# A change to a kernel

A Trainium2 kernel in Tile. Each change is traced through the code before it is run; then its result is given, and at the end why.

## The inputs

From the reference program:

~~~python
D_MODEL = 2048
BATCH = 1
SEQ = 256
DEPTH = 2
DIFF_HEADS = 8
DIFF_HD = 64
DIFF_VD = 2 * DIFF_HD
DIFF_W = DIFF_HEADS * DIFF_VD
Q_BLOCK = 128
ROPE_THETA = 10000.0
LRU_W = 512
LRU_BLOCKS = 8
LRU_BD = LRU_W // LRU_BLOCKS
CONV_W = 4
LRU_C = 8.0
GLA_HEADS = 4
GLA_DK = 64
GLA_DV = 128
GLA_KW = GLA_HEADS * GLA_DK
GLA_VW = GLA_HEADS * GLA_DV
GLA_RANK = 16
GLA_NORMALIZER = 16.0
GLA_CHUNK = 64
D_MIX = DIFF_W + LRU_W + GLA_VW
IN_SIZES = (DIFF_HEADS * 2 * DIFF_HD, DIFF_HEADS * 2 * DIFF_HD, DIFF_W,
            LRU_W, LRU_W,
            GLA_KW, GLA_KW, GLA_VW, GLA_VW, GLA_RANK)
N_IN = sum(IN_SIZES)
D_FF = -(-8 * D_MODEL // (3 * 256)) * 256
NORM_EPS = 1e-6
kernel_name = 'hybrid_diffattn_rglru_gla_parallel_heads'
_first_inputs = setup_inputs
_narrow_inputs = setup_inputs
~~~

The reference program's inputs, by name, type and shape:

~~~text
x: float32 [1, 256, 2048]
pre_mix_norm: float32 [2, 2048]
post_mix_norm: float32 [2, 2048]
pre_ffn_norm: float32 [2, 2048]
post_ffn_norm: float32 [2, 2048]
w_in: float32 [2, 2048, 5648]
w_out: float32 [2, 2048, 2048]
lambda_q1: float32 [2, 64]
lambda_k1: float32 [2, 64]
lambda_q2: float32 [2, 64]
lambda_k2: float32 [2, 64]
diff_subln: float32 [2, 128]
conv_w: float32 [2, 4, 512]
conv_b: float32 [2, 512]
w_rgate: float32 [2, 8, 64, 64]
b_rgate: float32 [2, 512]
w_igate: float32 [2, 8, 64, 64]
b_igate: float32 [2, 512]
lru_lambda: float32 [2, 512]
w_gla_gate_up: float32 [2, 16, 256]
b_gla_gate: float32 [2, 256]
gla_norm: float32 [2, 128]
w_ffn_gate: float32 [2, 2048, 5632]
w_ffn_up: float32 [2, 2048, 5632]
w_ffn_down: float32 [2, 5632, 2048]
~~~

## The kernel

This version passes the check below. Parts that the changes do not touch are left out, as marked.

~~~python
import math
from collections import Counter
from contextlib import ExitStack
import concourse.bass as bass
import concourse.tile as tile
from concourse import mybir
from concourse._compat import with_exitstack
from concourse.masks import make_identity
F32 = mybir.dt.float32
F32R = mybir.dt.float32r
BF16 = mybir.dt.bfloat16
I32 = mybir.dt.int32
U32 = mybir.dt.uint32
AF = mybir.ActivationFunctionType
ALU = mybir.AluOpType
AX = mybir.AxisListType
P = 128
S = 256
NT = 2
D = 2048
DC = D // P
F = 5632
DEPTH = 2
EPS = 1e-6
NEG = -1e30
NV = 136
V_PREMIX, V_PREFFN, V_CONVW, V_CONVB, V_BR, V_BI, V_LAM, V_BG, V_GN, V_SUB = (
    0, 32, 64, 96, 104, 112, 120, 128, 132, 134)
B_Q, B_K, B_V = ((0, 512), (512, 512)), ((1024, 512), (1536, 512)), ((2048, 512), (2560, 512))
B_LG, B_LX, B_QK, B_GV, B_GO0, B_GO1 = (3072, 512), (3584, 512), (4096, 512), (4608, 512), (5120, 264), (5384, 264)
IN_ORDER = (B_Q[0], B_K[0], B_V[0], B_Q[1], B_K[1], B_V[1], B_LX, B_QK, B_GO0, B_GO1, B_GV, B_LG)
OUT_CHUNKS = (0, 1, 2, 3, 4, 5, 6, 7, 12, 13, 14, 15, 8, 9, 10, 11)
FFN_PARTS = ((0, 4), (4, 8), (8, 11))
NRAW = 4
NHI = 10
LOOK = 8
SKEW = 6
W_X = 20.0
X_AT = 4
W_NORM = (3.2, 4.5)
W_NB = 1.0
class Lane:
    def __init__(self):
        self.clk, self.jobs, self.free, self.done, self.use = 0.0, [], {}, {}, Counter()
    def add(self, rank, gen):
        job = [rank, gen, 0.0, None, 0.0, None]
        self.jobs.append(job)
        self._next(job)
    def _next(self, job):
        try:
            wait, job[3], job[4], job[5] = next(job[1])
            job[2] = self.clk + wait
        except StopIteration:
            self.jobs.remove(job)
    def _at(self, job):
        if job[5] is not None and not job[5]():
            return math.inf
        return max(job[2], self.free.get(job[3], 0.0))
    def _run(self, job):
        if job[3] is not None:
            self.free[job[3]] = self.clk + job[4]
        self._next(job)
    def tick(self, n=2):
        for _ in range(n):
            ready = [j for j in self.jobs if self._at(j) <= self.clk]
            if ready:
                self._run(min(ready, key=lambda j: j[0]))
    def idle(self):
        self.clk += 0.1
        self.tick()
    def require(self, *names):
        while not all(self.done.get(n) for n in names):
            job = min(self.jobs, key=self._at)
            assert self._at(job) < math.inf, [(j[0], j[1].__name__, j[1].gi_frame.f_lineno, j[3]) for j in self.jobs]
            self.clk = max(self.clk, self._at(job))
            self._run(job)
    def has(self, *names):
        return lambda: all(self.done.get(n) for n in names)
HELD = math.inf
class Engine:
    def __init__(self, lane, engine, fixed, per):
        self.lane, self.engine, self.fixed, self.per, self.free = lane, engine, fixed, per, 0.0
    def __getattr__(self, name):
        def issue(*args, **kwargs):
            out = kwargs.get("out", args[0] if args else None)
            start = max(self.free, self.lane.clk)
            self.free = start + self.fixed + self.per * math.prod(out.shape[1:])
            return getattr(self.engine, name)(*args, **kwargs)
        return issue
    def through(self, lag=0.25, tag=None, hold=0.0, cond=None):
        return (max(0.0, self.free - self.lane.clk) + lag, tag, hold, cond)
NOW = (0.0, None, 0.0, None)
def after(us):
    return (us, None, 0.0, None)
@with_exitstack
def tile_hybrid_trunk(ctx, tc, x, xT, w_in, w_out, w_gate, w_up, w_down, post_norms, lams,
                      vecs, wbd, w_gup, ropes, out):
    nc = tc.nc
    PS = bass.MemoryType.PSUM
    lane = Lane()
    done = lane.done
    dve, act = Engine(lane, nc.vector, 0.13, 1.05e-3), Engine(lane, nc.scalar, 0.12, 0.83e-3)
    ctx.enter_context(tc.manual_schedule())
    cst = ctx.enter_context(tc.tile_pool(name="cst", bufs=1))
    pw = ctx.enter_context(tc.tile_pool(name="pw", bufs=1))
    pm = ctx.enter_context(tc.tile_pool(name="pm", bufs=1))
    pt = ctx.enter_context(tc.tile_pool(name="pt", bufs=4))
    pp = ctx.enter_context(tc.tile_pool(name="pp", bufs=1, space=PS))
    vec = cst.tile([P, NV], F32, tag="vec", name="vec")
    nc.sync.dma_start(out=vec, in_=vecs)
    xs = [cst.tile([P, D], F32, tag=f"x{t}", name=f"x{t}") for t in range(NT)]
    rope = cst.tile([P, 2, NT, 64], F32, tag="rope", name="rope")
    ident = cst.tile([P, P], F32, tag="ident", name="ident")
    make_identity(nc, ident)
    ident_b = cst.tile([P, P], BF16, tag="identb", name="ident_b")
    nc.gpsimd.tensor_copy(ident_b, ident)
    cmask = cst.tile([P, P], BF16, tag="cmask", name="cmask")
    nc.gpsimd.memset(cmask, 0.0)
    nc.gpsimd.affine_select(out=cmask, in_=cmask, compare_op=ALU.is_ge, fill=NEG, base=0,
                            pattern=[[-1, P]], channel_multiplier=1)
    keep_f = pt.tile([P, 512], F32, tag="junk", name="keep_f", bufs=1)[:, :P]
    nc.gpsimd.memset(keep_f, 1.0)
    nc.gpsimd.affine_select(out=keep_f, in_=keep_f, compare_op=ALU.is_ge, fill=0.0, base=0,
                            pattern=[[1, P]], channel_multiplier=-1)
    nc.gpsimd.memset(keep_f[0:64, 64:128], 0.0)
    keep = cst.tile([P, P], U32, tag="keep", name="keep")
    nc.gpsimd.tensor_copy(keep, keep_f)
    cont = cst.tile([P, S], F32, tag="cont", name="cont")
    nc.gpsimd.memset(cont, 1.0)
    nc.gpsimd.memset(cont.rearrange("p (c j) -> p c j", j=64)[:, :, 0:1], 0.0)
    def vcol(base, l, n, i):
        j = base + l * n + i
        return vec[:, j:j + 1]
    blocks = []
    for l in range(DEPTH):
        blocks += [(w_in[l][:, n0:n0 + n], range(DC)) for n0, n in IN_ORDER]
        cols = [slice(b * 512, (b + 1) * 512) for b in range(4)]
        blocks += [(w_out[l][:, c], OUT_CHUNKS) for c in cols]
        for f0, f1 in FFN_PARTS:
# ... lines 140 to 143 left out
    for src, chunks in blocks:
        starts.append(2 * len(pieces))
        pieces += [(src, chunks[i]) for i in range(0, len(chunks), 2)]
    raws, parts_of = [], []
    before_load, before_split = {}, {}
    def load():
        src, c = pieces[len(raws)]
        before_load.pop(len(raws), lambda: None)()
        n = src.shape[1]
        raw = pw.tile([P, 2, 512], F32, tag="raw", name="raw", bufs=NRAW)[:, :, :n]
        nc.sync.dma_start(out=raw, in_=src[c * P:(c + 2) * P, :].rearrange("(c p) n -> p c n", p=P))
        raws.append(raw)
    def split():
        j = len(parts_of)
# ... lines 158 to 162 left out
        hi = pw.tile([P, 512], F32R, tag="hi", name="hi", bufs=NHI)[:, :n]
        lo = pw.tile([P, 512], F32R, tag="lo", name="lo", bufs=NHI)[:, :n]
        act.copy(hi, r)
        dve.free = max(dve.free, act.free)
        dve.tensor_tensor(out=lo, in0=r, in1=hi.bitcast(F32), op=ALU.subtract)
        parts_of.append((hi, lo))
        if j % 2 and len(raws) < len(pieces):
            load()
    def feed(upto):
        while len(parts_of) < min(upto, 2 * len(pieces)):
            split()
    turn = [0]
    def block(ah, al, nm, evac, skew=0, need=None, fresh=False):
        src, chunks = blocks[turn[0]]
        base = starts[turn[0]]
        turn[0] += 1
        n = src.shape[1]
        acc = [pp.tile([P, 512], F32, tag="acc", name=nm, bufs=4)[:, :n] for _ in range(NT)]
        last = len(chunks) - 1
        at = [0, 0]
        def unit(t):
            i = at[t]
            c = chunks[i]
            if need is not None:
                lane.require(need(c))
            feed(base + i + 1)
            hi, lo = parts_of[base + i]
            sl = slice(t * P, (t + 1) * P)
            nc.tensor.matmul(acc[t], ah[:, c, sl], hi, start=(i == 0), stop=False)
            nc.tensor.matmul(acc[t], ah[:, c, sl], lo, start=False, stop=False)
            nc.tensor.matmul(acc[t], al[:, c, sl], hi, start=False, stop=(i == last))
            lane.clk += 3 * (n / 2400 + 0.0025)
            at[t] += 1
            if i == last:
                evac(t, acc[t])
            if n == 512 or i % 2:
                lane.tick()
            feed(base + min(at) + LOOK)
        if not fresh:
            for step in range(len(chunks) + skew):
                for t in range(NT):
                    if 0 <= step - skew * t <= last:
                        unit(t)
            return
        while min(at) <= last:
            able = [t for t in range(NT) if at[t] <= last and at[0] - at[1] < (LOOK if t == 0 else 99)
                    and done.get(("h", t, at[t]), math.inf) <= lane.clk]
            if able:
                unit(min(able, key=lambda t: at[t]))
            else:
                lane.idle()
    def rsqrt(y, ss, n, inv, pre=None):
        v = pt.tile([P, n], F32, tag=f"rs_v{n}", name="rs_v", bufs=2)
        if pre is None:
            dve.tensor_scalar(v, ss, inv, EPS, op0=ALU.mult, op1=ALU.add)
        else:
            dve.scalar_tensor_tensor(out=v, in0=ss, scalar=inv, in1=pre,
                                           op0=ALU.mult, op1=ALU.mult)
            yield NOW
            dve.tensor_scalar(v, v, EPS, None, op0=ALU.add)
        yield NOW
        i1 = pt.tile([P, n], I32, tag=f"rs_i{n}", name="rs_i", bufs=2)
        dve.tensor_scalar(i1, v.bitcast(I32), 1, None, op0=ALU.logical_shift_right)
        yield NOW
        dve.tensor_scalar(y.bitcast(I32), i1, -1, 0x5F3759DF, op0=ALU.mult, op1=ALU.add)
        q = pt.tile([P, n], F32, tag=f"rs_q{n}", name="rs_q", bufs=2)
        for _ in range(3):
# ... lines 230 to 237 left out
        yield NOW
    def split_scaled(hi, lo, src, scale):
        if scale is None:
            act.copy(hi, src)
            dve.tensor_tensor(out=lo, in0=src, in1=hi.bitcast(F32), op=ALU.subtract)
        else:
            act.activation(hi, src, AF.Copy, scale=scale)
            dve.scalar_tensor_tensor(out=lo, in0=src, scalar=scale, in1=hi.bitcast(F32),
                                           op0=ALU.mult, op1=ALU.subtract)
    def turned(src, tag, name):
        if tag == "sc":
            tp = pp.tile([P, 2, 512], F32, tag="sc", name=name, bufs=1)[:, 0, :]
        else:
            tp = pp.tile([P, 512], F32, tag=tag, name=name, bufs=1)
        tp = tp.rearrange("p (c t) -> p c t", c=4)
        for c in range(4):
            nc.tensor.transpose(tp[:, c, :], src[:, c * P:(c + 1) * P], ident)
        lane.clk += 0.44
        return tp
    def parts(name):
        return pm.tile([P, DC, S], F32R, tag="big", name=name, bufs=5)
    def s4(name):
        return pm.tile([P, 4, S], F32, tag="s4", name=name, bufs=NS4)
    def wide(name, tag="rp"):
        return pm.tile([P, 512], F32, tag=tag, name=name, bufs={"rp": 3, "e": 2, "on": 1}[tag])
    def token_scale(sc):
        ss = pt.tile([P, NT, 4], F32, tag="ssx", name="ssx", bufs=2)
        for b in range(4):
            for t in range(NT):
                junk = pt.tile([P, 512], F32, tag="junk", name="junk", bufs=1)
                act.activation(junk, xs[t][:, b * 512:(b + 1) * 512], AF.Square,
                                     accum_out=ss[:, t, b:b + 1])
                yield NOW
        s1 = pt.tile([P, NT], F32, tag="ss2", name="ss2", bufs=2)
        dve.tensor_reduce(out=s1, in_=ss, axis=AX.X, op=ALU.add)
        yield NOW
        yield from rsqrt(sc, s1, NT, 1.0 / D)
        done["scale"] = done.get("scale", 0) + 1
    n_scales = [0]
    def new_scale():
        n_scales[0] += 1
        sc = pt.tile([P, NT], F32, tag="scale", name="scale", bufs=2)
        return sc, [sc[:, t:t + 1] for t in range(NT)]
    def scale_known():
        while done.get("scale", 0) < n_scales[0]:
            lane.idle()
    def load_gain(i, sl):
        g = pm.tile([P, 512], F32, tag="gain", name="gain")
        nc.gpsimd.dma_start(out=g, in_=post_norms[i:i + 1, sl].to_broadcast([P, 512]))
        return g
    def boundary(t, mw, ssb, gain0, hh, hl):
        s1 = pt.tile([P, 1], F32, tag="ss1", name="ss1")
        dve.tensor_reduce(out=s1, in_=ssb[t], axis=AX.X, op=ALU.add)
        dve.tensor_scalar(s1, s1, 1.0 / D, EPS, op0=ALU.mult, op1=ALU.add)
        act.sqrt(s1, s1)
        r = pt.tile([P, 1], F32, tag="rpost", name="rpost")
        dve.reciprocal(r, s1)
        def add(b):
            sl = slice(b * 512, (b + 1) * 512)
            dve.scalar_tensor_tensor(out=xs[t][:, sl], in0=mw[:, t, sl], scalar=r,
                                           in1=xs[t][:, sl], op0=ALU.mult, op1=ALU.add)
            if gain0 is None:
                (nc.scalar if b % 2 else nc.sync).dma_start(out=out[t * P:(t + 1) * P, sl], in_=xs[t][:, sl])
        if gain0 is None:
            for b in range(4):
                add(b)
            return
        add(0)
        add(1)
        for b, tag in enumerate(("tr", "o", "sc", "tr")):
            yield (W_NORM[t] if b == 0 else W_NB), tag, 1.6, None
            tp = turned(xs[t][:, b * 512:(b + 1) * 512], tag, name="tpx")
            for c in range(4):
                cc, ts = 4 * b + c, slice(t * P, (t + 1) * P)
                split_scaled(hh[:, cc, ts], hl[:, cc, ts], tp[:, c, :],
                             vec[:, gain0 + cc:gain0 + cc + 1])
                done["h", t, cc] = lane.clk + 0.8 + 0.3 * c
            if b < 2:
                add(b + 2)
    def finish(b, mw, ssb, gain, nxt, add=False):
        sl = slice(b * 512, (b + 1) * 512)
        def evac(t, acc):
            m = mw[:, t, sl]
            if add:
                dve.tensor_tensor(out=m, in0=m, in1=acc, op=ALU.add)
                acc = m
            junk = pt.tile([P, 512], F32, tag="junk", name="junk", bufs=1)
            act.activation(junk, acc, AF.Square, accum_out=ssb[t][:, b:b + 1])
            dve.tensor_tensor(out=m, in0=acc, in1=gain, op=ALU.mult)
            if b == 2 and t == 1:
                w = pt.tile([P, 1], F32, tag="warm", name="warm", bufs=1)
                act.sqrt(w, ssb[1][:, 2:3])
            if b == 3:
                lane.add(-2 + t, boundary(t, mw, ssb, *nxt))
        return evac
    def next_norm(gain0):
        for k in [k for k in done if k[0] == "h"]:
            del done[k]
        return [gain0, parts("hh"), parts("hl")]
    hh, hl = parts("hh"), parts("hl")
    xts = {}
    def load_xT(p):
        xts[p] = pm.tile([P, 2, S], F32, tag="s4", name="xt", bufs=NS4)
        nc.sync.dma_start(out=xts[p], in_=xT[2 * p * P:(2 * p + 2) * P, :].rearrange("(c p) t -> p c t", p=P))
    def split_xT(p):
        for c in range(2):
            cc = 2 * p + c
            split_scaled(hh[:, cc, :], hl[:, cc, :], xts[p][:, c, :], vec[:, V_PREMIX + cc:V_PREMIX + cc + 1])
    def load_x(p):
        t, sl = p % 2, slice(p // 2 * 512, p // 2 * 512 + 512)
        nc.sync.dma_start(out=xs[t][:, sl], in_=x[t * P:(t + 1) * P, sl])
        if p == 0:
            nc.sync.dma_start(out=rope, in_=ropes)
    for p in range(DC // 2):
        before_load[p] = lambda p=p: (load_xT(p), p >= X_AT and load_x(p - X_AT))
        before_split[2 * p] = lambda p=p: split_xT(p)
        if p >= DC // 2 - X_AT:
            before_load[X_AT + p] = lambda p=p: load_x(p)
    for _ in range(NRAW):
        load()
    for l in range(DEPTH):
# ... lines 359 to 361 left out
        nlam = pt.tile([P, 1], F32, tag="nlam", name="nlam", bufs=2)
        subw = pt.tile([P, 1], F32, tag="subw", name="subw", bufs=2)
        sp4 = pt.tile([P, 4], F32, tag="sp4", name="sp4", bufs=2)
        nbg = pt.tile([P, 2], F32, tag="nbg", name="nbg", bufs=2)
        wg = pm.tile([P, 2, 4, P], F32, tag="wbd", name="wg")
        wgu = pm.tile([16, S], F32, tag="wgu", name="wgu")
        def small_parameters():
# ... lines 369 to 374 left out
            lsum = pt.tile([P, 2], F32, tag="lsum", name="lsum", bufs=1)
            yield NOW
            dve.tensor_reduce(out=lsum, in_=lamt[:, 4:6], axis=AX.X, op=ALU.add)
            yield after(1.0)
            lexp = pt.tile([P, 2], F32, tag="lexp", name="lexp", bufs=1)
            act.activation(lexp, lsum, AF.Exp)
            ay = pt.tile([P, 4], F32, tag="l4", name="ay", bufs=5)
            lv = vec[:, V_LAM + 4 * l:V_LAM + 4 * l + 4]
            act.activation(ay, lv, AF.Abs)
            act.activation(ay, ay, AF.Exp, scale=-1.0)
            yield after(2.0)
            dve.tensor_scalar(nlam, lexp[:, 1:2], lexp[:, 0:1], -lam_init,
                                    op0=ALU.subtract, op1=ALU.add)
            dve.tensor_scalar(subw, vcol(V_SUB, l, 1, 0), 1.0 - lam_init, None, op0=ALU.mult)
            dve.tensor_scalar(nbg, vec[:, V_BG + 2 * l:V_BG + 2 * l + 2], -1.0, None, op0=ALU.mult)
            az, az2, apoly = (pt.tile([P, 4], F32, tag="l4", name="az", bufs=5) for _ in range(3))
            dve.tensor_scalar(az, ay, 2.0, None, op0=ALU.add)
# ... lines 392 to 403 left out
            dve.scalar_tensor_tensor(out=apoly, in0=apoly, scalar=1.0, in1=az,
                                           op0=ALU.add, op1=ALU.mult)
            dve.tensor_scalar(sp4, lv, -1.0, 0.0, op0=ALU.mult, op1=ALU.max)
            yield NOW
            dve.scalar_tensor_tensor(out=sp4, in0=apoly, scalar=2.0, in1=sp4,
                                           op0=ALU.mult, op1=ALU.add)
            yield NOW
            dve.tensor_scalar(sp4, sp4, 4.0, None, op0=ALU.mult)
            done[l, "small"] = True
        def each(rank, early, rest, *args):
            made = [None, None]
            def evac(t, acc):
                if t == 0:
                    scale_known()
                made[t] = early(t, acc)
                if t == 1 and rest is not None:
                    lane.add(rank, rest(made, *args))
            return evac
        def rotate(t, acc):
            a3 = acc.rearrange("p (g d) -> p g d", d=64)
# ... lines 424 to 427 left out
            for h in range(2):
                so, si = slice(32 * h, 32 * h + 32), slice(32 * (1 - h), 32 * (1 - h) + 32)
                sin = rope[:, 1, t:t + 1, so].to_broadcast([P, 8, 32])
                dve.scalar_tensor_tensor(out=t2[:, :, so], in0=a3[:, :, si], scalar=s2[t],
                                               in1=sin, op0=ALU.mult, op1=ALU.mult)
            dve.tensor_tensor(out=t1, in0=t1, in1=t2, op=ALU.add)
            return t1.rearrange("p g d -> p (g d)")
        def ready(made, name):
            done[name] = True
            yield NOW
        def rotated(made, o, scale, name):
            for t in range(NT):
                yield dve.through(0.25, "tr", 1.0) if t == 0 else act.through(0.0, "tr", 1.0)
                tp = turned(made[t], "tr", name="tpq")
                act.mul(o[:, :, t * P:(t + 1) * P], tp, scale)
            done[name] = True
        def scaled(func, dst=None):
            def early(t, acc):
                o = wide("sb") if dst is None else dst(t)
                act.activation(o, acc, func, scale=s2[t])
                return o
            return early
        def attention(g, qt, qT, kT, v):
            nk = (qt + 1) * P
            rsum = pt.tile([P, 4, 2], F32, tag="rsum", name="rsum")
            ssq = pt.tile([P, 4], F32, tag="ssq", name="ssq")
            po = []
            def head(h):
                prev = (l, g, qt, h - 1) if h else (l, g, 0, 3) if qt else (l, g - 1, 1, 3)
                yield 0.3, None, 0.0, lane.has((l, "q", g), (l, "k", g), (l, "v", g), (l, "small"), (prev, "s"))
                yield 0.0, "sc", HELD, lambda: lane.use["e"] < 2
                done[(l, g, qt, h), "s"] = True
                lane.use["e"] += 1
                sps = pp.tile([P, 2, 512], F32, tag="sc", name="sps", bufs=1)
                for m in range(2):
                    r0 = slice(64 * m, 64 * m + 64)
                    nc.tensor.matmul(sps[:, m, :nk], qT[r0, h, qt * P:(qt + 1) * P],
                                     kT[r0, h, :nk], start=True, stop=False)
                    nc.tensor.matmul(sps[:, m, qt * P:nk], ident_b, cmask, start=False, stop=True)
                lane.clk += 0.55 if qt == 0 else 0.98
                yield after(0.3)
                nm = pt.tile([P, 2], F32, tag="nm", name="nm")
                dve.tensor_reduce(out=nm, in_=sps[:, :, :nk], axis=AX.X, op=ALU.max, negate=True)
                yield dve.through()
                e = wide("e", "e").rearrange("p (m k) -> p m k", m=2)
                esum = pt.tile([P, 2], F32, tag="esum", name="esum")
                for m in range(2):
                    act.activation(e[:, m, :nk], sps[:, m, :nk], AF.Exp, bias=nm[:, m:m + 1],
                                         accum_out=esum[:, m:m + 1])
                lane.free["sc"] = act.free + W_SC
                yield act.through()
                dve.reciprocal(rsum[:, h, :], esum)
                yield NOW
                ncf = pt.tile([P, 1], F32, tag="ncf", name="ncf")
# ... lines 482 to 488 left out
                tp = pp.tile([P, 2, P], F32, tag="tr", name="tpa", bufs=1)
# ... lines 490 to 493 left out
                aT = pt.tile([P, 2, P], F32, tag="aT", name="aT", bufs=2)
# ... lines 495 to 497 left out
                if h == 0:
                    po.append(pp.tile([P, 4, P], F32, tag="o", name="po", bufs=1))
# ... lines 500 to 506 left out
                junk = pt.tile([P, 512], F32, tag="junk", name="junk", bufs=1)[:, :P]
# ... lines 508 to 510 left out
            def norm():
                yield 0.0, None, 0.0, lane.has(*(((l, g, qt, h), "end") for h in range(4)))
                r0sq = pt.tile([P, 4], F32, tag="r0sq", name="r0sq", bufs=2)
                dve.tensor_tensor(out=r0sq, in0=rsum[:, :, 0], in1=rsum[:, :, 0], op=ALU.mult)
                rr = pt.tile([P, 4], F32, tag="rr", name="rr", bufs=2)
# ... lines 516 to 532 left out
        def lru_x(made, tiles):
            lru = tiles["lru"] = pm.tile([P, 4, 4, S], F32, tag="big", name="lru", bufs=5)
# ... lines 535 to 552 left out
            for gi, gate in enumerate((tau, ig)):
                for c2 in range(2):
                    yield dve.through(0.25, "sc", HELD, lane.has((l, "small")))
                    ps = pp.tile([P, 2, 512], F32, tag="sc", name="psg", bufs=1)
# ... lines 557 to 590 left out
        def lru_g(made, tiles):
            for t in range(NT):
                yield act.through(0.25, "tr", 2.0, lane.has((l, "hs")))
                hs = tiles["hs"]
                tp = turned(made[t], "tr", name="tp_lg")
                sl = slice(t * P, (t + 1) * P)
                dve.tensor_tensor(out=hs[:, :, sl], in0=hs[:, :, sl], in1=tp, op=ALU.mult)
                yield dve.through()
                split_scaled(yh[:, 8:12, sl], yl[:, 8:12, sl], hs[:, :, sl], None)
                done[l, "lru", t] = True
        def gla_qk(made, tiles):
            yield act.through(0.25, None, 0.0, lane.has((l, "y", 0, 1)))
            qkT = tiles["qkT"] = s4("qkT")
            for t in range(NT):
                yield act.through(0.0, "tr", 1.0)
                tp = turned(made[t], "tr", name="tp_gqk")
                act.copy(qkT[:, :, t * P:(t + 1) * P], tp)
                lane.free["tr"] = act.free + W_TR
            done[l, "qkT"] = True
        def gla_gates(made, tiles):
            lr = tiles["lr"]
            yield act.through(0.25, "tr", 1.2)
            tpl = pp.tile([16, NT, P], F32, tag="tr", name="tpl", bufs=1)
# ... lines 614 to 616 left out
            lrT = pt.tile([16, NT, P], F32, tag="lrT", name="lrT", bufs=1)
            act.copy(lrT, tpl)
            yield act.through(0.25, "sc", HELD, lane.has((l, "small"), (l, "qkT")))
            pz = pp.tile([P, 2, 512], F32, tag="sc", name="pz", bufs=1)
# ... lines 621 to 641 left out
            nlast = pt.tile([P, 2, 4], F32, tag="nlast", name="nlast", bufs=1)
# ... lines 643 to 645 left out
            dec = tiles["dec"] = pt.tile([P, 2, 4], F32, tag="dec", name="dec", bufs=1)
# ... lines 647 to 674 left out
            for t in range(NT):
                yield dve.through(0.25, "sc", HELD)
                ps = pp.tile([P, 2, 512], F32, tag="sc", name="psa", bufs=1)
                for h in range(4):
                    r0, a, sl = slice(64 * (h % 2), 64 * (h % 2) + 64), h // 2, slice(t * P, (t + 1) * P)
                    nc.tensor.matmul(ps[:, h % 2, a * P:(a + 1) * P], enb[r0, a, sl], eb[r0, a, sl],
                                     start=True, stop=True)
                lane.clk += 0.87
                yield after(0.3)
                for h in range(4):
                    dve.copy_predicated(att[:, t, h, :], keep, ps[:, h % 2, h // 2 * P:(h // 2 + 1) * P])
                lane.free["sc"] = dve.free + W_SC
            yield 0.3, "tr", 1.5, None
            tpk = pp.tile([P, NT, 2, P], F32, tag="tr", name="tpk", bufs=1)
            for t in range(NT):
                for a in range(2):
                    nc.tensor.transpose(tpk[:, t, a, :], ekd[:, a, t * P:(t + 1) * P], ident)
            lane.clk += 0.44
            act.copy(kn, tpk)
            done[l, "kn"] = True
        def gla_out(made, tiles):
            vg, sgo = tiles["vg"], tiles["sgo"]
            st = [None]
            for c in range(3):
                yield dve.through(0.25, "tr", HELD, lane.has((l, "kn")))
                kn, dec, eb, att = (tiles[k] for k in ("kn", "dec", "eb", "att"))
                rk, t = slice(64 * (c % 2), 64 * (c % 2) + 64), c // 2
                pk = pp.tile([P, 2, P], F32, tag="tr", name="pk", bufs=1)
                for h in range(4):
                    r0, a = slice(64 * (h % 2), 64 * (h % 2) + 64), h // 2
                    nc.tensor.matmul(pk[r0, a, :], kn[rk, t, a, r0], vg[rk, t, h * P:(h + 1) * P],
                                     start=True, stop=True)
                lane.clk += 0.87
                yield after(0.3)
                sn = tiles["states"][c]
                if c == 0:
                    dve.tensor_copy(sn, pk)
                else:
                    for a in range(2):
                        dve.scalar_tensor_tensor(out=sn[:, a, :], in0=st[-1][:, a, :],
                                                       scalar=dec[:, a, c:c + 1], in1=pk[:, a, :],
                                                       op0=ALU.mult, op1=ALU.add)
                lane.free["tr"] = dve.free + W_TR
                st.append(sn)
            for t in range(NT):
                yield dve.through(0.25, "sc", HELD, lambda: lane.use["e"] < 2)
                pb = pp.tile([P, 2, 512], F32, tag="sc", name="pog", bufs=1)
                po = [pb[:, h % 2, h // 2 * P:(h // 2 + 1) * P] for h in range(4)]
                for h in range(4):
                    r0, a = slice(64 * (h % 2), 64 * (h % 2) + 64), h // 2
                    vh = vg[:, t, h * P:(h + 1) * P]
                    for m in ((slice(0, 64), slice(64, P)) if t == 0 else (slice(0, P),)):
                        nc.tensor.matmul(po[h][m], att[:, t, h, m], vh, start=True,
                                         stop=(t == 0 and m.start == 0))
                        for c in (2 * t, 2 * t + 1):
                            ro = slice(64 * (c % 2), 64 * (c % 2) + 64)
                            if c > 0 and m.start <= ro.start < m.stop:
                                nc.tensor.matmul(po[h][ro], eb[r0, a, 64 * c:64 * c + 64], st[c][r0, a, :],
                                                 start=False, stop=True)
                lane.use["e"] += 1
                lane.clk += 1.9 if t == 1 else 2.2
                yield after(0.4)
                ssq = pt.tile([P, 4], F32, tag="ssq", name="ssq")
                for h in range(4):
                    junk = pt.tile([P, 512], F32, tag="junk", name="junk", bufs=1)[:, :P]
# ... lines 740 to 742 left out
                rr = pt.tile([P, 4], F32, tag="rr", name="rr", bufs=2)
# ... lines 744 to 746 left out
                for h in range(4):
                    dve.scalar_tensor_tensor(out=on[:, h * P:(h + 1) * P], in0=po[h], scalar=rr[:, h:h + 1],
                                                   in1=sgo[:, t, h * P:(h + 1) * P], op0=ALU.mult, op1=ALU.mult)
                lane.free["sc"] = dve.free
                yield dve.through(0.25, "tr", 2.0)
                tp = turned(on, "tr", name="tpog")
                lane.use["e"] -= 1
                sl = slice(t * P, (t + 1) * P)
                split_scaled(yh[:, 12:16, sl], yl[:, 12:16, sl], tp, vcol(V_GN, l, 1, 0))
            done[l, "gla"] = True
        def in_block(evac, n0, fresh=False):
            block(hh, hl, f"in{n0}", evac, fresh=fresh)
        if l == 0:
            lane.add(1, chain(after(W_X), token_scale(sc)))
        else:
            lane.add(1, chain((0.0, None, 0.0, lane.has(("h", 1, DC - 1))), token_scale(sc)))
        tiles = {}
        for g in range(2):
            qT, kT, v = s4("qT"), s4("kT"), s4("v")
            v = v.rearrange("p a b -> p (a b)").rearrange("p (t n) -> p t n", t=NT)
            if l == 0 and g == 0:
                held = []
                in_block(lambda t, acc: held.append(acc), B_Q[0][0])
                ev = each(0, rotate, rotated, qT, 0.125, (l, "q", g))
                kv = each(0, rotate, rotated, kT, 1.0, (l, "k", g))
                lane.add(6, small_parameters())
                def held_back():
                    yield 0.0, None, 0.0, lambda: "scale" in done
                    ev(0, held[0])
                    yield after(2.0)
                    ev(1, held[1])
                    done["held"] = True
                def late(t, acc):
                    lane.require("held")
                    kv(t, acc)
                lane.add(1, held_back())
                in_block(late, B_K[0][0])
            else:
                in_block(each(0, rotate, rotated, qT, 0.125, (l, "q", g)), B_Q[g][0], fresh=(g == 0))
                if g == 0:
                    lane.add(6, small_parameters())
                in_block(each(0, rotate, rotated, kT, 1.0, (l, "k", g)), B_K[g][0])
            in_block(each(0, scaled(AF.Copy, lambda t: v[:, t, :]), ready, (l, "v", g)), B_V[g][0])
            if g == 0:
                yh, yl = parts("yh"), parts("yl")
            for qt in range(NT):
                attention(g, qt, qT, kT, v)
        in_block(each(4, scaled(AF.Copy), lru_x, tiles), B_LX[0])
        def qk(t, acc):
            lane.require((l, "xp"))
            return scaled(AF.Copy)(t, acc)
        def lg(t, acc):
            lane.require((l, "cum"))
            return scaled(AF.Gelu_apprx_tanh)(t, acc)
        in_block(each(1, qk, gla_qk, tiles), B_QK[0])
        def rows(name, *needs):
            if name not in tiles:
                lane.require(*needs)
                tiles[name] = s4(name).rearrange("p a b -> p (a b)").rearrange("p (t n) -> p t n", t=NT)
            return tiles[name]
        lr = tiles["lr"] = pt.tile([P, NT, 16], F32, tag="lr", name="lr", bufs=1)
        def low_rank(t, acc):
            act.activation(lr[:, t, :], acc[:, 248:264], AF.Copy, scale=s2[t])
            act.activation(tiles["sgo"][:, t, 264:512], acc[:, 0:248], AF.Silu, scale=s2[t])
        in_block(each(3, scaled(AF.Silu, lambda t: rows("sgo", (l, "y", 0, 1))[:, t, 0:264]), None), B_GO0[0])
        in_block(each(3, low_rank, gla_gates, tiles), B_GO1[0])
        in_block(each(3, scaled(AF.Copy, lambda t: rows("vg", (l, "y", 1, 1), (l, "xc"))[:, t, :]), gla_out, tiles), B_GV[0])
        in_block(each(2, lg, lru_g, tiles), B_LG[0])
        def y_ready(c):
            if c < 8:
                return (l, "y", c // 4, 1)
            return (l, "lru", 1) if c < 12 else (l, "gla")
        mw = pm.tile([P, NT, D], F32, tag="big", name="mw", bufs=5)
        ssb = [pt.tile([P, 4], F32, tag="ssb", name="ssb") for _ in range(NT)]
        nxt = None
        for b in range(4):
            gain = load_gain(2 * l, slice(b * 512, (b + 1) * 512))
            if b == 3:
                nxt = next_norm(V_PREFFN + 16 * l)
            block(yh, yl, f"op{b}", finish(b, mw, ssb, gain, nxt), SKEW if b == 3 else 0, need=y_ready)
        hh, hl = nxt[1:]
        sf, s2f = new_scale()
        lane.add(1, chain((0.0, None, 0.0, lane.has(("h", 1, DC - 1))), token_scale(sf)))
        mw = pm.tile([P, NT, D], F32, tag="big", name="mw", bufs=5)
        ssb = [pt.tile([P, 4], F32, tag="ssb", name="ssb") for _ in range(NT)]
        for part, (f0, f1) in enumerate(FFN_PARTS):
            uh, ul = parts("uh"), parts("ul")
            for f in range(f0, f1):
                sg = [None, None]
                def gate(t, acc):
                    if t == 0:
                        scale_known()
                    sg[t] = wide("sg", ("rp", "e")[f % 2])
                    act.activation(sg[t], acc, AF.Silu, scale=s2f[t])
                def up(t, acc):
                    dve.scalar_tensor_tensor(out=sg[t], in0=acc, scalar=s2f[t], in1=sg[t],
                                                   op0=ALU.mult, op1=ALU.mult)
                    if t == 1:
                        lane.add(0, hidden(f - f0, f, sg, uh, ul))
                def hidden(c4, f, sg, uh, ul):
                    for t in range(NT):
                        tag = "tr" if t == 0 else "o"
                        yield (dve.through(0.25, tag, 2.0) if t == 0 else (0.0, tag, 2.0, None))
                        tp = turned(sg[t], tag, name="tpu")
                        split_scaled(uh[:, 4 * c4:4 * c4 + 4, t * P:(t + 1) * P],
                                     ul[:, 4 * c4:4 * c4 + 4, t * P:(t + 1) * P], tp, None)
                    done[l, "hid", f] = True
                block(hh, hl, "gate", gate, fresh=(f == 0))
                block(hh, hl, "up", up)
            for b in range(4):
                sl = slice(b * 512, (b + 1) * 512)
                def keep_rows(t, acc):
                    m = mw[:, t, sl]
                    if part == 0:
                        dve.tensor_copy(m, acc)
                    else:
                        dve.tensor_tensor(out=m, in0=m, in1=acc, op=ALU.add)
                evac = keep_rows
                if part == len(FFN_PARTS) - 1:
                    gain = load_gain(2 * l + 1, sl)
                    if b == 3:
                        nxt = [None, None, None] if l + 1 == DEPTH else next_norm(V_PREMIX + 16 * (l + 1))
                    evac = finish(b, mw, ssb, gain, nxt, add=True)
                block(uh, ul, "down", evac, SKEW if part == len(FFN_PARTS) - 1 and b == 3 else 0,
                      need=lambda c: (l, "hid", f0 + c // 4))
        hh, hl = nxt[1:]
def chain(first, job):
    yield first
    yield from job
NS4 = 6
W_SC = 0.0
W_TR = 0.0
W_SM = 0.25
W_AT = 0.25
def kernel(**inputs):
# ... lines 882 to 885 left out
    L = DEPTH
    def cols(v, per):
        return v.reshape(L * per, P).T
    vecs = np.concatenate([
        cols(a["pre_mix_norm"], 16), cols(a["pre_ffn_norm"], 16), cols(a["conv_w"], 16),
        cols(a["conv_b"], 4), cols(a["b_rgate"], 4), cols(a["b_igate"], 4), cols(a["lru_lambda"], 4),
        cols(a["b_gla_gate"], 2), cols(a["gla_norm"], 1), cols(a["diff_subln"], 1)], axis=1)
    wbd = np.zeros((L, P, 2, 4, P), np.float32)
    for gi, name in enumerate(("w_rgate", "w_igate")):
        w = a[name].reshape(L, 4, 2, 64, 64)
        for j in range(2):
            wbd[:, 64 * j:64 * j + 64, gi, :, 64 * j:64 * j + 64] = w[:, :, j].transpose(0, 2, 1, 3)
    lams = np.stack([a["lambda_q1"], a["lambda_k1"], a["lambda_q2"], a["lambda_k2"]], axis=1)
    post = np.stack([a["post_mix_norm"], a["post_ffn_norm"]], axis=1).reshape(2 * L, D)
    inv = (np.float32(10000.0) ** (-np.arange(0, 64, 2, dtype=np.float32) / np.float32(64))).astype(np.float32)
    ang = np.arange(S, dtype=np.float32)[:, None] * inv[None, :]
# ... lines 902 to 912 left out
    for name, v in host.items():
        arrays[f"in_{name}_dram"] = v
        args.append(nc.dram_tensor(f"in_{name}_dram", v.shape, mybir.dt.from_np(v.dtype), kind="ExternalInput").ap())
    args.append(nc.dram_tensor("out_0_dram", (S, D), F32, kind="ExternalOutput").ap())
    with tile.TileContext(nc) as tc:
        tile_hybrid_trunk(tc, *args)
    r = run_bass_kernel_spmd(nc, [arrays], core_ids=[0])
    return r.results[0]["out_0_dram"].reshape(1, S, D)
~~~

## The check

Each version is built for the chip and then run in the instruction-level simulator with its race detector on. The run must end, and the outputs must be finite and agree with the reference within bounds. A version can fail by a data race, a semaphore race, a deadlock, NaN or inf, wrong values, a read of memory that it has not written, or a refusal by the build. The simulator fills memory that was never written with NaN and refuses most reads of bytes that still belong to an earlier tile. Tile gives a tile its slot at its first write; tiles of one tag take their slots in the order in which the code first writes them, while other ready work may be reordered; a deadlock over slots is found when the kernel is built.

## Change 1, to the kernel above

~~~diff
--- before.py
+++ after.py
@@ -37,8 +37,10 @@
 SKEW = 6
 W_X = 20.0
 X_AT = 4
-W_NORM = (3.2, 4.5)
-W_NB = 1.0
+W_NORM = 0.25
+LOOK_F = 4
+LOOK_S = 9
+TAIL = 4
 class Lane:
     def __init__(self):
         self.clk, self.jobs, self.free, self.done, self.use = 0.0, [], {}, {}, Counter()
@@ -197,7 +199,12 @@
                 evac(t, acc[t])
             if n == 512 or i % 2:
                 lane.tick()
-            feed(base + min(at) + LOOK)
+            if skew:
+                feed(base + min(min(at) + LOOK_S, last + 1 + TAIL))
+            elif fresh and ("h", 1, 7) not in done:
+                feed(base + at[0] + LOOK_F)
+            else:
+                feed(base + min(at) + LOOK)
         if not fresh:
             for step in range(len(chunks) + skew):
                 for t in range(NT):
@@ -285,17 +292,20 @@
         g = pm.tile([P, 512], F32, tag="gain", name="gain")
         nc.gpsimd.dma_start(out=g, in_=post_norms[i:i + 1, sl].to_broadcast([P, 512]))
         return g
-    def boundary(t, mw, ssb, gain0, hh, hl):
+    def boundary(t, rows, mw, ssb, gain, gain0, hh, hl):
         s1 = pt.tile([P, 1], F32, tag="ss1", name="ss1")
-        dve.tensor_reduce(out=s1, in_=ssb[t], axis=AX.X, op=ALU.add)
-        dve.tensor_scalar(s1, s1, 1.0 / D, EPS, op0=ALU.mult, op1=ALU.add)
+        dve.free = max(dve.free, act.free)
+        dve.tensor_scalar(s1, ssb[t][:, 3:4], 1.0 / D, ssb[t][:, 4:5], op0=ALU.mult, op1=ALU.add)
         act.sqrt(s1, s1)
+        dve.tensor_tensor(out=mw[:, t, 3 * 512:], in0=rows, in1=gain, op=ALU.mult)
         r = pt.tile([P, 1], F32, tag="rpost", name="rpost")
         dve.reciprocal(r, s1)
+        ready = []
         def add(b):
             sl = slice(b * 512, (b + 1) * 512)
             dve.scalar_tensor_tensor(out=xs[t][:, sl], in0=mw[:, t, sl], scalar=r,
-                                           in1=xs[t][:, sl], op0=ALU.mult, op1=ALU.add)
+                                     in1=xs[t][:, sl], op0=ALU.mult, op1=ALU.add)
+            ready.append(dve.free)
             if gain0 is None:
                 (nc.scalar if b % 2 else nc.sync).dma_start(out=out[t * P:(t + 1) * P, sl], in_=xs[t][:, sl])
         if gain0 is None:
@@ -305,13 +315,18 @@
         add(0)
         add(1)
         for b, tag in enumerate(("tr", "o", "sc", "tr")):
-            yield (W_NORM[t] if b == 0 else W_NB), tag, 1.6, None
+            yield (ready[b] - lane.clk + W_NORM, tag, HELD, None)
             tp = turned(xs[t][:, b * 512:(b + 1) * 512], tag, name="tpx")
-            for c in range(4):
-                cc, ts = 4 * b + c, slice(t * P, (t + 1) * P)
-                split_scaled(hh[:, cc, ts], hl[:, cc, ts], tp[:, c, :],
-                             vec[:, gain0 + cc:gain0 + cc + 1])
-                done["h", t, cc] = lane.clk + 0.8 + 0.3 * c
+            ts = slice(t * P, (t + 1) * P)
+            for cc in range(4 * b, 4 * b + 4):
+                act.activation(hh[:, cc, ts], tp[:, cc % 4, :], AF.Copy, scale=vec[:, gain0 + cc:gain0 + cc + 1])
+            dve.free = max(dve.free, act.free)
+            for cc in range(4 * b, 4 * b + 4):
+                dve.scalar_tensor_tensor(out=hl[:, cc, ts], in0=tp[:, cc % 4, :],
+                                         scalar=vec[:, gain0 + cc:gain0 + cc + 1],
+                                         in1=hh[:, cc, ts].bitcast(F32), op0=ALU.mult, op1=ALU.subtract)
+                done["h", t, cc] = dve.free
+            lane.free[tag] = dve.free
             if b < 2:
                 add(b + 2)
     def finish(b, mw, ssb, gain, nxt, add=False):
@@ -320,15 +335,21 @@
             m = mw[:, t, sl]
             if add:
                 dve.tensor_tensor(out=m, in0=m, in1=acc, op=ALU.add)
+                act.free = max(act.free, dve.free)
                 acc = m
             junk = pt.tile([P, 512], F32, tag="junk", name="junk", bufs=1)
             act.activation(junk, acc, AF.Square, accum_out=ssb[t][:, b:b + 1])
+            if b == 3:
+                lane.add(-2 + t, boundary(t, acc, mw, ssb, gain, *nxt))
+                return
             dve.tensor_tensor(out=m, in0=acc, in1=gain, op=ALU.mult)
-            if b == 2 and t == 1:
-                w = pt.tile([P, 1], F32, tag="warm", name="warm", bufs=1)
-                act.sqrt(w, ssb[1][:, 2:3])
-            if b == 3:
-                lane.add(-2 + t, boundary(t, mw, ssb, *nxt))
+            if b == 2:
+                rest = ssb[t][:, 4:5]
+                dve.tensor_reduce(out=rest, in_=ssb[t][:, 0:3], axis=AX.X, op=ALU.add)
+                dve.tensor_scalar(rest, rest, 1.0 / D, EPS, op0=ALU.mult, op1=ALU.add)
+                if t == 1:
+                    w = pt.tile([P, 1], F32, tag="warm", name="warm", bufs=1)
+                    act.sqrt(w, rest)
         return evac
     def next_norm(gain0):
         for k in [k for k in done if k[0] == "h"]:
@@ -817,7 +838,7 @@
                 return (l, "y", c // 4, 1)
             return (l, "lru", 1) if c < 12 else (l, "gla")
         mw = pm.tile([P, NT, D], F32, tag="big", name="mw", bufs=5)
-        ssb = [pt.tile([P, 4], F32, tag="ssb", name="ssb") for _ in range(NT)]
+        ssb = [pt.tile([P, 5], F32, tag="ssb", name="ssb") for _ in range(NT)]
         nxt = None
         for b in range(4):
             gain = load_gain(2 * l, slice(b * 512, (b + 1) * 512))
@@ -828,7 +849,7 @@
         sf, s2f = new_scale()
         lane.add(1, chain((0.0, None, 0.0, lane.has(("h", 1, DC - 1))), token_scale(sf)))
         mw = pm.tile([P, NT, D], F32, tag="big", name="mw", bufs=5)
-        ssb = [pt.tile([P, 4], F32, tag="ssb", name="ssb") for _ in range(NT)]
+        ssb = [pt.tile([P, 5], F32, tag="ssb", name="ssb") for _ in range(NT)]
         for part, (f0, f1) in enumerate(FFN_PARTS):
             uh, ul = parts("uh"), parts("ul")
             for f in range(f0, f1):
~~~

### Trace

**Step 1. Hunks in order.**
- Constants: `W_NORM = 0.25`, `LOOK_F = 4`, `LOOK_S = 9` and `TAIL = 4` arrive; `W_NB` goes.
- `unit`: the look-ahead feed of tags `hi` and `lo` (10 slots each) gets three branches.
- `boundary`: new arguments `rows` and `gain`. It reads `ssb` columns 3 and 4, multiplies the last column block by the gain itself, holds PSUM tags `tr`, `o`, `sc`, `tr` with HELD, and groups four ACT writes of `hh` before four DVE writes of `hl`.
- `finish`: b = 3 goes straight to `boundary`; b = 2 fills column 4.
- Two `ssb` allocations grow from `[P, 4]` to `[P, 5]`.

**Step 2. Is column 4 written before `boundary` reads it?** `finish` with b = 0, 1, 2 writes columns 0 to 2 through `accum_out`. At b = 2, `tensor_reduce(out=rest, in_=ssb[t][:, 0:3])` writes column 4, followed by the scale and EPS. At b = 3 the Square writes column 3 before `lane.add`. The sum is s3/D + (s0+s1+s2)/D + EPS, the same quantity as before. The operand `ssb[t][:, 4:5]` is a [P, 1] fp32 scalar, which the Trainium skill's VectorE page allows.

**Step 3. Is `mw` block 3 written before `add(3)`?** `tensor_tensor(out=mw[:, t, 3 * 512:], in0=rows, in1=gain)` runs inside the first `next` that `Lane.add` makes. For `add=True`, `rows` is `m`, so the operation is elementwise in place, after the Square has read it. For the mixer, `rows` is `acc`, the only PSUM input of that operation. `add(3)` comes later. Values hold.

**Step 4. HELD tags.** `_run` sets `free[tag]` to infinity, then `_next` runs the body, which ends in `lane.free[tag] = dve.free` before the next yield. The tag becomes finite again. No Python-level starvation arises, but the time at which the tag frees is now the modelled end of DVE work.

**Step 5. The skewed feed.** `min(min(at) + LOOK_S, last + 1 + TAIL)` is at most min(at)+9, within 10 slots. At the block's end `parts_of` stands at next base + 4.

**Step 6. The fresh feed.** `feed(base + at[0] + LOOK_F)` counts from tile row 0, while a `hi` slot frees only after the matmuls of both rows. Part k shares a slot with part k-10. With at[1] = 0 and at[0] = 7 the call is `feed(base + 11)`. It issues part 10, whose slot is still owed to part 0's `unit(1)`. The guard allows this: `at[0] - at[1] < (LOOK if t == 0 else 99)` lets row 0 advance to 8. The old call never went beyond min(at)+8. Question: has row 1's first `hh` write been issued by then?

**Step 7. Clock run for the first FFN gate block.** One 512-wide unit costs 3·(0.2133+0.0025) = 0.65. Let T0 = 0 be row 0's evac in the skewed block. Seven row-1 units follow (i = 9 to 15), 4.53 in all, plus two `turned` calls at 0.44: row 1's evac is near 5.4. A 512-wide DVE operation costs 0.67, a 128-wide one 0.264, a one-column one 0.13.

DVE for row 0: it starts after the Square at 0.545. Scalar, gain product, reciprocal, add(0) and add(1) give ready[0] = 2.14 and ready[1] = 2.81. Two splits (feed 19 and 20) bring 4.15. b = 0 ends at 5.2, add(2) at 5.9, b = 1 at 6.9, add(3) at 7.6. The keys `h,0,0..7` then lie between 4.4 and 6.9.

Row 1's `boundary` takes DVE to 9.9, with its ready[0] near 9.2.

**Step 8. Fresh block trips, from clock 5.4.**
- at[0] = 1: clock 6.05, feed 5, DVE 10.5.
- at[0] = 2: 6.7. The tick issues row 0's b = 2 on `sc` (ready[2]+0.25 = 6.1), clock 7.14, DVE 11.6; feed 6 gives 12.3.
- at[0] = 3: 7.8, feed 7, DVE 12.9.
- at[0] = 4: 8.4. The tick issues row 0's b = 3 on `tr` (ready 7.85), clock 8.9, DVE 14.0, so `lane.free["tr"]` = 14.0; feed 8.
- at[0] = 5 and 6: 9.5 and 10.2, feeds 9 and 10. All ten slots are now taken.
- at[0] = 7: 10.8. Row 1's b = 0 needs `tr`, free only at 14.0, so it has not been issued. `feed(base + 11)` issues part 10.

Keys `h,0,4..6` are at most 6.7, so row 0 never idles on the way.

**Step 9. Is the margin an artefact of rounding?** Without the fresh splits, the DVE total through row 0's b = 3 is still about 12.0, above 10.8. The branch condition `("h", 1, 7) not in done` holds, since row 1 has made no such key yet.

**Step 10. The wait cycle.** The queue on ACT holds `act.copy(hi, r)` for part 10, then later the `act.activation(hh[:, cc, ts], ...)` of row 1. The copy waits for `matmul(acc[1], ah[:, c, sl], hi)` with part 0. That matmul reads `hh` chunk 0 of row 1, which is the ACT write behind the copy. The Trainium skill's TensorE page states that ACT is strict FIFO, so nothing later passes the copy. `tc.manual_schedule()` points to the written order being kept, though its body is not printed. The left-out lines in `split` precede the printed `hi` allocation, and `NHI = 10` is visible.

**Step 11. Remaining places.** The final boundary has `gain0 is None` and returns after four adds. The grouped ACT and DVE writes cover the same `cc` values with the same scale. The accumulator rows are consumed at once by `boundary`, so tag `acc` frees. These give no second fault.

**Step 12. Weighing.** Values and first writes look sound. The fault met first is the eleventh weight part claimed while row 1 has consumed none: ACT waits on PE and PE on ACT. The forecast is a deadlock over the `hi` slots, likely reported at build. The remaining doubt is whether the scheduler could move row 1's ready `hh` writes ahead of the copy.

Verdict before the run: it deadlocks (chance of passing: 24 in 100).

### Result

The version deadlocked.

~~~text
DeadlockException: Deadlock detected!
Tile gain_9972 (needed by I-9973, InstDMACopy from kernel.py::293) is waiting for a slot of tag 'gain' (without tag= or offset=, a tile's tag is its name) of pool 'pm' (bufs=1); all of that tag's slots are held by gain_9814.
Tile hi_4193 (needed by I-4195, InstTensorCopy from kernel.py::90) is waiting for a slot of tag 'hi' (without tag= or offset=, a tile's tag is its name) of pool 'pw' (bufs=10); all of that tag's slots are held by hi_4010, hi_4020, hi_4042, hi_4049, hi_4119, hi_4139, hi_4148, hi_4168, hi_4177, hi_4184.
Tile raw_4204 (needed by I-4205, InstDMACopy from kernel.py::156) is waiting for a slot of tag 'raw' (without tag= or offset=, a tile's tag is its name) of pool 'pw' (bufs=4); all of that tag's slots are held by raw_4053, raw_4143, raw_4172, raw_4188.
If the tiles on a line above must be live at the same time, raise bufs= for their tag or give some of them another tag.
  line 938, in kernel: with tile.TileContext(nc) as tc:
~~~

## Trying a fix

Steps 6, 8 and 10 found it: hi_4193 is part 10, and the ten holders hi_4010 to hi_4184 are parts 0 to 9. The raw and gain lines follow from that stop. The fresh feed must also stay within NHI parts of the slower row.

~~~diff
--- before.py
+++ after.py
@@ -203,5 +203,5 @@
                 feed(base + min(min(at) + LOOK_S, last + 1 + TAIL))
             elif fresh and ("h", 1, 7) not in done:
-                feed(base + at[0] + LOOK_F)
+                feed(base + min(at[0] + LOOK_F, min(at) + NHI))
             else:
                 feed(base + min(at) + LOOK)
~~~

With row 1 at zero the feed now stops after part 9, so part 10 is written only after row 1 has issued its first unit, whose hh writes then stand ahead of the copy on ACT. The skewed feed reaches at most nine ahead and the last branch eight. Held back splits shift the modelled clocks and so the written order. A later fault over the PSUM tags or the grouped writes could have been hidden, but none shows in the printed lines. Chance of passing: 88 in 100.

The patched version passed the check.

The run confirms that bounding the fresh feed by `min(at) + NHI` removes the deadlock; the patched version was not run on a chip. The patch cures the fault. The guard lets row 0 lead row 1 by at most 8 units, so `at[0] + LOOK_F` never exceeds `min(at) + 12`: the bound gives up at most two parts of look-ahead at a time, and keeps `LOOK_F` wherever ten slots allow it. The skewed feed, `TAIL` and the grouped writes passed in the same run, but no run tested them alone.

## Why change 1 failed

A split may claim a `hi` slot only if the matmuls of both rows that free it can run without anything written later on ACT. The code gives the slot count, the release after both rows and `tc.manual_schedule()`, under which ACT keeps the written order; the Trainium skill's TensorE page adds that ACT is strict FIFO. Before the change, `feed(base + min(at) + LOOK)` protected these lines by staying at most 8 parts ahead of the slower row.

On a chip. The build stops while the instructions are being ordered, so no program exists and nothing reaches a chip.

The trace in hindsight. The verdict of a deadlock was right. Steps 6 to 10 decided it and hold: the slot count in step 6, the clock run in steps 7 and 8, the margin in step 9 and the ACT-PE cycle in step 10. Recounted, 5.4 + 7 × 0.65 + 2 × 0.44 gives about 10.8, and DVE 9.9 plus three splits of 0.67 (feeds 5, 6 and 7) and two groups of 1.06 (row 0's b = 2 and b = 3) gives about 14.0.

Step 10 leaned on the unprinted body of `tc.manual_schedule()` and on left-out lines of `split`. The message answers the doubt in step 12: row 1's `hh` writes were not moved ahead of the copy. The patched version passed with the skewed feed and the new `boundary` unchanged, which agrees with steps 5 and 11.

To carry over. When a prefetch depth over a shared ring of slots is recounted from the faster of two consumers, either bound it by the slower one, or show that nothing which that consumer needs in order to free the slot is issued behind the prefetch on the same in-order engine.
